# A change to a kernel

A Trainium2 kernel in Tile for eight cores. Each change is traced through the code before it is run; then its result is given, and at the end why.

## The inputs

From the reference program:

~~~python
D_MODEL = 2048
BATCH = 1
SEQ = 256
DEPTH = 1
D_MLSTM = D_MODEL // 2
N_MLSTM_HEADS = 4
DV_HEAD = D_MLSTM // N_MLSTM_HEADS
DQK_HEAD = DV_HEAD // 2
D_QK = N_MLSTM_HEADS * DQK_HEAD
MLSTM_CHUNK = 128
CONV_WIDTH = 4
D_GMLP = D_MODEL - D_MLSTM
N_GMLP_GROUPS = 8
GMLP_GROUP = D_GMLP // N_GMLP_GROUPS
SPATIAL_CHUNK = 128
D_FF = 5632
N_SUBLAYERS = 3
N_MOD = 3
EPS = 1e-6
D_IN = 2 * D_QK + 2 * D_MLSTM + 2 * N_MLSTM_HEADS + 2 * D_GMLP
SPLITS = tuple(np.cumsum([D_QK, D_QK, D_MLSTM, D_MLSTM, N_MLSTM_HEADS, N_MLSTM_HEADS, D_GMLP])[:].tolist())
kernel_name = "hymba_style_mlstm_gmlp_macaron_adaln"
_first_inputs = setup_float32
_narrow_inputs = setup_float32
~~~

The reference program's inputs, by name, type and shape, before any split over the cores:

~~~text
x: bfloat16 [1, 256, 2048]
c: bfloat16 [1, 2048]
w_ada: bfloat16 [1, 2048, 18432]
b_ada: bfloat16 [1, 18432]
g_pre: bfloat16 [1, 3, 2048]
g_post: bfloat16 [1, 3, 2048]
w_ff_gate: bfloat16 [1, 2, 2048, 5632]
w_ff_up: bfloat16 [1, 2, 2048, 5632]
w_ff_down: bfloat16 [1, 2, 5632, 2048]
w_in: bfloat16 [1, 2048, 5128]
conv_w: bfloat16 [1, 4, 1024]
conv_b: bfloat16 [1, 1024]
b_igate: bfloat16 [1, 4]
b_fgate: bfloat16 [1, 4]
g_mhnorm: bfloat16 [1, 4, 256]
gmlp_ln_g: bfloat16 [1, 1024]
gmlp_ln_b: bfloat16 [1, 1024]
w_spatial: bfloat16 [1, 8, 128, 128]
b_spatial: bfloat16 [1, 8, 128]
w_out: bfloat16 [1, 2048, 2048]
~~~

## The kernel

This version passes the check below.

~~~python
import numpy as np
from concourse import mybir
import concourse.bass as bass
BF = mybir.dt.bfloat16
F32 = mybir.dt.float32
AF = mybir.ActivationFunctionType
ALU = mybir.AluOpType
AX = mybir.AxisListType
CORE = ("core_a", "core_b", "hbm")
EPS = 1e-6
GRP = [list(range(8))]
LNEXP = "natural_log_exp_and_others"
GELU = "gelu_apprx_tanh_and_others"
SILU = "silu_and_others"
KSC = 0.25 * 128 ** -0.5
def input_shard_spec():
    return {
        "w_ada": (None, CORE, None),
        "c": (None, CORE),
        "w_ff_gate": (None, None, None, CORE),
        "w_ff_up": (None, None, None, CORE),
        "w_ff_down": (None, None, CORE, None),
        "w_spatial": (None, CORE, None, None),
        "b_spatial": (None, CORE, None),
        "gmlp_ln_g": (None, CORE),
        "gmlp_ln_b": (None, CORE),
        "g_mhnorm": (None, ("core_a", "core_b"), "hbm"),
        "b_igate": (None, ("core_a", "core_b")),
        "b_fgate": (None, ("core_a", "core_b")),
    }
def kernel(tc, ins, outs):
    nc = tc.nc
    with (
        tc.sbuf_pool(name="one", bufs=1) as one,
        tc.sbuf_pool(name="two", bufs=2) as two,
        tc.sbuf_pool(name="ada", bufs=12) as adap,
        tc.psum_pool(name="acc", bufs=3) as accp,
        tc.psum_pool(name="sm", bufs=2) as smp,
    ):
        Kernel(tc, nc, ins, outs, one, two, adap, accp, smp).run()
class Ordered:
    def __init__(self, tc, eng):
        self._tc, self._eng = tc, eng
    def __getattr__(self, name):
        f = getattr(self._eng, name)
        def call(*a, **k):
            return self._tc.keep_in_program_order(f(*a, **k))
        return call
class Engines:
    def __init__(self, tc):
        nc = tc.nc
        self.tensor, self.vector, self.scalar = (Ordered(tc, e) for e in (nc.tensor, nc.vector, nc.scalar))
        self.sync, self.gpsimd, self.inline_tensor = nc.sync, nc.gpsimd, nc.inline_tensor
class Kernel:
    def __init__(self, tc, nc, ins, outs, one, two, adap, accp, smp):
        self.tc, self.nc, self.ins, self.out = tc, Engines(tc), ins, outs[0]
        self.one, self.two, self.adap, self.accp, self.smp = one, two, adap, accp, smp
        self.loads = []
        self.pid = nc.sync.partition_id()
    def mm(self, *a, **k):
        return self.nc.tensor.matmul(*a, **k)
    def tr(self, *a, **k):
        return self.nc.tensor.transpose(*a, **k)
    def act(self, out, in_, func, **k):
        return self.nc.scalar.activation(out, in_, func, **k)
    def table(self, name):
        self.nc.scalar.preload_act_table_set(name)
    def newton_rstd(self, out, in_, scale, steps=3):
        nc = self.nc
        n = out.shape[1]
        I32 = mybir.dt.int32
        x = self.two.tile([128, n], F32, name="nwx", tag=f"nwx{n}")
        y = self.two.tile([128, n], F32, name="nwy", tag=f"nwy{n}")
        t = self.two.tile([128, n], F32, name="nwt", tag=f"nwt{n}")
        nc.vector.tensor_scalar(out=x[:], in0=in_, scalar1=scale, scalar2=EPS, op0=ALU.mult, op1=ALU.add)
        nc.vector.tensor_scalar(out=y[:].bitcast(I32), in0=x[:].bitcast(I32), scalar1=-0.5, scalar2=1597463007.0, op0=ALU.mult, op1=ALU.add)
        for i in range(steps):
            nc.vector.tensor_tensor(t[:], y[:], y[:], op=ALU.mult)
            nc.vector.scalar_tensor_tensor(t[:], t[:], -0.5, x[:], op0=ALU.mult, op1=ALU.mult)
            nc.vector.scalar_tensor_tensor(out if i == steps - 1 else y[:], t[:], 1.5, y[:], op0=ALU.add, op1=ALU.mult)
    def load(self, out, in_, depth=3):
        ins = self.nc.sync.dma_start(out=out, in_=in_)
        if depth and len(self.loads) >= depth:
            self.tc.add_manual_dep(
                ins.ins, self.loads[-depth].ins.name,
                mybir.DependencyInfo(mybir.DependencyClass.Sync, mybir.DependencyReason.DATA),
                reason="limit queued loads",
            )
        self.loads.append(ins)
        return ins
    def bank(self, half):
        return self.accp.tile([128, 512], F32, name=f"acc{half}", tag=f"acc{half}")
    def sm(self, dtype=F32):
        return self.smp.tile([128, 512 if dtype == F32 else 1024], dtype, name="sm", tag="sm")
    def exchange(self, dst, src, pattern, stream):
        with self.tc.collective(replica_groups=GRP, shared_outs=[dst], sems=1, stream=stream) as cc:
            (sem,) = cc.sems
            kind = "rearrange" if "(S p)" in pattern else "repeat"
            cc.remote_dma_broadcast_einops(dst, src, remote_sem=sem, **{kind: pattern})
            cc.wait_inc(sem, 16, acquire=[dst])
    def setup(self):
        nc, one, ins = self.nc, self.one, self.ins
        tab = np.zeros((128, 272), np.float32)
        tab[:, 0:128] = np.eye(128)
        tab[:, 128:256] = np.triu(np.ones((128, 128)))
        for i in range(128):
            tab[i, 256 + i % 16] = 1.0
        self.c_bf = one.tile([128, 2], BF, name="c_bf")
        nc.scalar.dma_start(out=self.c_bf[:], in_=ins["c"][0, :].rearrange("(p k) -> p k", k=2))
        self.ctab = one.tile([128, 272], F32, name="tab")
        nc.sync.dma_start(out=self.ctab[:], in_=nc.inline_tensor(tab, name="ctab")[:, :])
        self.identf = self.ctab[:, 0:128]
        self.U01 = self.ctab[:, 128:256]
        self.ident = one.tile([128, 128], BF, name="ident")
        nc.vector.tensor_copy(self.ident[:], self.ctab[:, 0:128])
        self.gsel = one.tile([128, 16], BF, name="gsel")
        nc.vector.tensor_copy(self.gsel[:], self.ctab[:, 256:272])
        self.ones = one.tile([128, 128], BF, name="ones")
        nc.vector.memset(self.ones[:], 1.0)
        self.eps = one.tile([128, 1], F32, name="eps")
        nc.vector.memset(self.eps[:], EPS)
        self.onec = one.tile([128, 1], F32, name="onec")
        nc.vector.memset(self.onec[:], 1.0)
        self.load_rows()
        self.silc = one.tile([128, 2], BF, name="silc")
        self.act(self.silc[:], self.c_bf[:], AF.Silu)
        self.wgu = one.tile([128, 16, 1408], BF, name="wgu")
        self.wd = one.tile([128, 6, 2048], BF, name="wd")
        nc.gpsimd.memset(self.wd[0:64, 0, :], 0.0)
        self.modT = one.tile([128, 144], F32, name="modT")
        self.der = {}
    def load_rows(self):
        nc, one, ins = self.nc, self.one, self.ins
        b = ins["b_ada"][0, :].rearrange("(q f) -> q f", f=128)
        self.rows1 = one.tile([128, 128], BF, name="rows1")
        nc.scalar.dma_start(out=self.rows1[:], in_=b[0:128, :])
        self.rows2 = one.tile([128, 128], BF, name="rows2")
        nc.scalar.dma_start(out=self.rows2[0:16, :], in_=b[128:144, :])
        nc.scalar.dma_start(out=self.rows2[16:64, :], in_=ins["g_pre"][0].rearrange("s (q f) -> (s q) f", f=128))
        nc.scalar.dma_start(out=self.rows2[64:112, :], in_=ins["g_post"][0].rearrange("s (q f) -> (s q) f", f=128))
    def rows_T(self):
        nc = self.nc
        ps = self.sm(BF)
        self.tr(ps[:, 0:128], self.rows1[:], self.ident[:])
        self.tr(ps[:, 128:240], self.rows2[0:112, :], self.ident[0:112, 0:112])
        self.bT = self.one.tile([128, 240], F32, name="bT")
        nc.vector.tensor_copy(self.bT[:], ps[:, 0:240])
    def ada_load(self, c0, n):
        tiles = []
        for i in range(2 * n):
            t = self.adap.tile([128, 2, 512], BF, name="wada", tag="wada")
            lo = c0 * 1024 + i * 512
            self.load(t[:], self.ins["w_ada"][0, :, lo:lo + 512].rearrange("(p k) c -> p k c", k=2), depth=4)
            tiles.append(t)
        return tiles
    def ada_mm(self, tiles, ps):
        for i, t in enumerate(tiles):
            for j in range(4):
                for k in range(2):
                    self.mm(ps[:, i * 4 + j:i * 4 + j + 1], lhsT=t[:, k, j * 128:(j + 1) * 128],
                                          rhs=self.silc[:, k:k + 1], start=k == 0, stop=k == 1)
    def ada_send(self, c0, n, ps):
        w = n * 8
        src = self.one.tile([128, w], F32, name=f"mods{c0}")
        self.nc.vector.tensor_copy(src[:], ps[:, 0:w])
        dst = self.one.tile([128, 8, w], F32, name=f"modr{c0}")
        self.exchange(dst[:], src[:], "R p f -> S p R f", "M")
        return dst
    def ada_fin(self, c0, n, dst):
        nc, w = self.nc, n * 8
        red = self.one.tile([128, w], F32, name=f"modq{c0}")
        nc.vector.tensor_reduce(red[:], dst[:].rearrange("p r f -> p f r"), axis=AX.X, op=ALU.add)
        nc.vector.tensor_tensor(self.modT[:, c0 * 8:c0 * 8 + w], red[:], self.bT[:, c0 * 8:c0 * 8 + w], op=ALU.add)
    def mods(self, m):
        return self.modT[:, m * 16:(m + 1) * 16]
    def derive_s(self, j):
        t = self.one.tile([128, 16], F32, name=f"s{j}")
        self.nc.vector.scalar_tensor_tensor(t[:], self.mods(j * 3 + 1), 1.0, self.bT[:, 144 + j * 16:160 + j * 16], op0=ALU.add, op1=ALU.mult)
        self.der["s", j] = t
        self.der["sh", j] = self.mods(j * 3)
    def derive_g(self, j, coef):
        t = self.one.tile([128, 16], F32, name=f"gg{j}")
        self.nc.vector.scalar_tensor_tensor(t[:], self.mods(j * 3 + 2), coef, self.bT[:, 192 + j * 16:208 + j * 16], op0=ALU.mult, op1=ALU.mult)
        self.der["gg", j] = t
    def rstd(self, out, in_, scale):
        p, n = out.shape[0], out.shape[1]
        t = self.two.tile([128, 16], F32, name="lnt", tag="lnt")
        self.act(t[:p, :n], in_, AF.Ln, bias=self.eps[:p, :], scale=scale)
        self.act(out, t[:p, :n], AF.Exp, scale=-0.5)
    def load_x(self, half):
        t = self.one.tile([128, 2048], BF, name=f"x{half}", tag=f"x{half}")
        self.load(t[:], self.ins["x"][0, half * 128:(half + 1) * 128, :])
        return t
    def load_res(self):
        t = self.one.tile([32, 2048], BF, name="xown", tag="wgv")
        for h in range(2):
            self.nc.sync.dma_start(out=t[h * 16:(h + 1) * 16, :], in_=self.ins["x"][0, bass.ds(self.pid * 16 + h * 128, 16), :])
        self.xown = t
    def res_T(self):
        nc = self.nc
        ps = self.sm(BF)
        for ft in range(16):
            self.tr(ps[:, ft * 32:(ft + 1) * 32], self.xown[:, ft * 128:(ft + 1) * 128], self.ident[0:32, 0:32])
        self.xres = []
        v = ps[:, 0:512].rearrange("p (f h r) -> p f h r", h=2, r=16)
        for h in range(2):
            t = self.two.tile([128, 16, 16], F32, name=f"xres{h}", tag=f"xres{h}")
            nc.vector.tensor_copy(t[:], v[:, :, h, :])
            self.xres.append(t)
    def h0_ss(self, half, x):
        junk = self.one.tile([128, 2048], BF, name="xn", tag=f"part{half}")
        ss = self.one.tile([128, 1], F32, name=f"ss{half}")
        self.nc.scalar.activation(junk[:], x[:], AF.Square, accum_out=ss[:])
        return ss
    def h0_xn(self, half, x, ss):
        r = self.one.tile([128, 1], F32, name=f"rs{half}")
        self.newton_rstd(r[:], ss[:], 1.0 / 2048)
        xn = self.one.tile([128, 2048], BF, name="xn", tag=f"part{half}")
        self.nc.vector.tensor_scalar(out=xn[:], in0=x[:], scalar1=r[:], scalar2=None, op0=ALU.mult)
        return xn
    def h0_T(self, half, xn):
        xps = []
        for g in range(2):
            ps = self.accp.tile([128, 1024], BF, name=f"acc{half}", tag=f"acc{half}")
            for i in range(8):
                ft = g * 8 + i
                self.tr(ps[:, i * 128:(i + 1) * 128], xn[:, ft * 128:(ft + 1) * 128], self.ident[:])
            xps.append(ps)
        return xps
    def h0_mod(self, half, xps):
        nc = self.nc
        hT = self.one.tile([128, 16, 128], BF, name=f"hT{half}", tag=f"hT{half}")
        s, sh = self.der["s", 0], self.der["sh", 0]
        for ft in range(16):
            src = xps[ft // 8][:, (ft % 8) * 128:(ft % 8 + 1) * 128]
            if ft % 2 == 0:
                nc.vector.tensor_scalar(out=hT[:, ft, :], in0=src, scalar1=s[:, ft:ft + 1], scalar2=sh[:, ft:ft + 1], op0=ALU.mult, op1=ALU.add)
            else:
                nc.scalar.activation(hT[:, ft, :], src, AF.Identity, bias=sh[:, ft:ft + 1], scale=s[:, ft:ft + 1])
        return lambda ft: hT[:, ft, :]
    def load_gu(self, idx, lo=0, hi=16, others=None):
        w = self.wgu
        for ft in range(lo, hi):
            for i, n in enumerate(("w_ff_gate", "w_ff_up")):
                self.load(w[:, ft, i * 704:(i + 1) * 704], self.ins[n][0, idx, ft * 128:(ft + 1) * 128, :], depth=5)
                if others is not None:
                    next(others, None)
        return w
    def load_down(self, idx):
        w = self.wd
        src = self.ins["w_ff_down"][0, idx]
        for j in range(6):
            p0 = 64 if j == 0 else 0
            r0 = 64 + 128 * (j - 1) if j else 0
            for n in range(2):
                self.load(w[p0:128, j, n * 1024:(n + 1) * 1024], src[r0:r0 + 128 - p0, n * 1024:(n + 1) * 1024], depth=4)
        return w
    def gu(self, half, w, hsl, res):
        nc = self.nc
        banks = [self.bank(half) for _ in range(3)]
        for ft in range(16):
            h = hsl(ft)
            for j in range(11):
                o = banks[j // 4][:, (j % 4) * 128:(j % 4 + 1) * 128]
                if len(h.shape) == 3:
                    o = o.rearrange("p (r c) -> p r c", r=8)
                self.mm(o, lhsT=w[:, ft, j * 128:(j + 1) * 128], rhs=h,
                                 start=(ft == 0 and j % 4 == 0), stop=ft == 15, skip_group_check=True)
            yield
        sg = self.two.tile([128, 6, 128], BF, name=f"sg{half}", tag="sg")
        aT = self.two.tile([128, 6, 128], BF, name=f"aT{half}", tag="aT")
        nc.gpsimd.memset(sg[0:64, 0, :], 0.0)
        b0 = banks[0][:].rearrange("p (j c) -> p j c", c=128)
        b1 = banks[1][:].rearrange("p (j c) -> p j c", c=128)
        b2 = banks[2][:].rearrange("p (j c) -> p j c", c=128)
        self.act(sg[64:128, 0:4, :], b0[0:64], AF.Silu)
        self.act(sg[0:64, 1:5, :], b0[64:128], AF.Silu)
        self.act(sg[64:128, 4:6, :], b1[0:64, 0:2], AF.Silu)
        self.act(sg[0:64, 5, :], b1[64:128, 0], AF.Silu)
        nc.vector.tensor_tensor(aT[:, 0:3, :], sg[:, 0:3, :], b1[:, 1:4], op=ALU.mult)
        nc.vector.tensor_tensor(aT[:, 3:6, :], sg[:, 3:6, :], b2[:, 0:3], op=ALU.mult)
        res.append(aT)
    def proj_out(self, half, lhs, rhs, nk):
        nc = self.nc
        part = self.one.tile([128, 2048], BF, name="part", tag=f"part{half}")
        for n in range(4):
            ps = self.bank(half)
            for k in range(nk):
                self.mm(ps[:], lhsT=lhs(k), rhs=rhs(k, n), start=k == 0, stop=k == nk - 1)
            if n % 2 == 0:
                nc.scalar.activation(part[:, n * 512:(n + 1) * 512], ps[:], AF.Copy)
            else:
                nc.vector.tensor_copy(part[:, n * 512:(n + 1) * 512], ps[:])
            yield
        recv = self.one.tile([128, 2048], BF, name="recv", tag=f"x{half}")
        self.exchange(recv[:], part[:], "R (S p) f -> S (R p) f", f"X{half}")
        self.recv[half] = recv
    def down(self, half, wd, aT):
        return self.proj_out(half, lambda k: aT[:, k, :], lambda k, n: wd[:, k, n * 512:(n + 1) * 512], 6)
    def norm(self, half, j):
        nc, two = self.nc, self.two
        recv = self.recv[half]
        ps = self.sm()
        yT = ps[:, 0:256].rearrange("p (f r) -> p f r", r=16)
        ps1, ps2 = self.bank(half), self.bank(half)
        for ft in range(16):
            self.mm(yT[:, ft, :], lhsT=recv[:, ft * 128:(ft + 1) * 128], rhs=self.gsel[:], start=True, stop=True)
        sq = two.tile([128, 16, 16], BF, name="sq", tag="sq")
        nc.scalar.activation(sq[:], yT, AF.Square)
        t = two.tile([128, 16, 16], F32, name="t", tag="nt")
        nc.vector.tensor_tensor(t[:], yT, self.bc(self.der["gg", j]), op=ALU.mult)
        yield
        for ft in range(16):
            self.mm(ps1[:, 0:16], lhsT=self.ones[:], rhs=sq[:, ft, :], start=ft == 0, stop=ft == 15)
        r1 = two.tile([128, 16], F32, name="r1", tag="r1")
        self.rstd(r1[:], ps1[:, 0:16], 1.0 / 2048)
        nc.vector.tensor_tensor(t[:], t[:], self.bcr(r1), op=ALU.mult)
        x1 = two.tile([128, 16, 16], F32, name=f"xres{half}", tag=f"xres{half}")
        if j == 2:
            x1 = two.tile([128, 16, 16], BF, name="xfin", tag="xfin")
        nc.vector.tensor_tensor(x1[:], t[:], self.xres[half][:], op=ALU.add)
        self.xres[half] = x1
        yield
        if j == 2:
            self.final(half, x1)
            return
        sq2 = two.tile([128, 16, 16], BF, name="sq", tag="sq")
        nc.scalar.activation(sq2[:], x1[:], AF.Square)
        u = two.tile([128, 16, 16], F32, name="u", tag="nt")
        nc.vector.tensor_tensor(u[:], x1[:], self.bc(self.der["s", j + 1]), op=ALU.mult)
        for ft in range(16):
            self.mm(ps2[:, 0:16], lhsT=self.ones[:], rhs=sq2[:, ft, :], start=ft == 0, stop=ft == 15)
        r2 = two.tile([128, 16], F32, name="r2", tag="r2")
        self.rstd(r2[:], ps2[:, 0:16], 1.0 / 2048)
        nc.vector.tensor_tensor(u[:], u[:], self.bcr(r2), op=ALU.mult)
        h = two.tile([128, 16, 16], BF, name="h", tag="h")
        nc.vector.tensor_tensor(h[:], u[:], self.bc(self.der["sh", j + 1]), op=ALU.add)
        hT = self.one.tile([128, 8, 256], BF, name=f"hT{half}", tag=f"hT{half}")
        self.exchange(hT[:], h[:].rearrange("p f r -> p (f r)"), "R p f -> S p R f", f"X{half}")
        self.hsl[half] = lambda ft: hT[:, :, ft * 16:(ft + 1) * 16]
        yield
    def bc(self, t):
        return t[:].unsqueeze(2).to_broadcast([128, 16, 16])
    def bcr(self, t):
        return t[:].unsqueeze(1).to_broadcast([128, 16, 16])
    def final(self, half, x1):
        nc = self.nc
        xr = self.one.tile([16, 2048], BF, name="xrow", tag=f"part{half}")
        for g in range(2):
            ps = self.sm(BF)
            for i in range(8):
                self.tr(ps[0:16, i * 128:(i + 1) * 128], x1[:, g * 8 + i, :], self.ident[:])
            if g == 0:
                nc.vector.tensor_copy(xr[:, 0:1024], ps[0:16, :])
            else:
                nc.scalar.activation(xr[:, 1024:2048], ps[0:16, :], AF.Copy)
        o = self.one.tile([128, 2048], BF, name="orow", tag=f"x{half}")
        self.exchange(o[:], xr[:], "R p f -> S (R p) f", f"X{half}")
        nc.sync.dma_start(out=self.out[0, half * 128:(half + 1) * 128, :], in_=o[:])
    def mixer_loads(self):
        nc, one, ins, pid = self.nc, self.one, self.ins, self.pid
        w = ins["w_in"]
        hd = pid // 2
        win = {}
        for name, off in (("q", hd * 128), ("k", hd * 128 + 512), ("v", pid * 128 + 1024), ("gv", pid * 128 + 4104),
                          ("o", pid * 128 + 2048), ("u", pid * 128 + 3080)):
            t = one.tile([128, 16, 128], BF, name=f"w{name}", tag=f"w{name}")
            for kh in range(2):
                self.load(t[:, kh * 8:(kh + 1) * 8, :], w[0, kh * 1024:(kh + 1) * 1024, bass.ds(off, 128)].rearrange("(k p) c -> p k c", p=128))
            win[name] = t
        self.win = win
    def mixer_params(self):
        nc, one, ins, pid = self.nc, self.one, self.ins, self.pid
        w = ins["w_in"]
        hd = pid // 2
        g = one.tile([128, 16, 8], BF, name="wgate")
        nc.sync.dma_start(out=g[:], in_= w[0, :, 3072:3080].rearrange("(k p) c -> p k c", p=128))
        yield
        self.wgate = g
        pm = np.zeros((8, 128, 24), np.float32)
        for r in range(8):
            pm[r, :, 0:8] = (np.arange(8) // 2 == r // 2) / 256.0
            pm[r, :, 8 + r // 2] = 1.0
        self.pm = one.tile([128, 24], F32, name="pm")
        nc.sync.dma_start(out=self.pm[:], in_=nc.inline_tensor(pm, name="pmtab")[bass.ds(pid, 1), :, :].rearrange("o p f -> (o p) f"))
        yield
        self.prow = one.tile([16, 128], BF, name="prow")
        for h in range(2):
            nc.sync.dma_start(out=self.prow[h * 4:h * 4 + 4, :], in_=ins["conv_w"][0, :, bass.ds(hd * 128 + h * 512, 128)])
            yield
            nc.sync.dma_start(out=self.prow[8 + h:9 + h, :], in_=ins["conv_b"][:, bass.ds(hd * 128 + h * 512, 128)])
            yield
        nc.sync.dma_start(out=self.prow[10:11, :], in_=ins["gmlp_ln_g"][:, :])
        yield
        nc.sync.dma_start(out=self.prow[11:12, :], in_=ins["g_mhnorm"][0])
        yield
        self.lnb = one.tile([128, 128], BF, name="lnb")
        nc.sync.dma_start(out=self.lnb[:], in_=ins["gmlp_ln_b"][0:1, :].to_broadcast([128, 128]))
        yield
        self.bsp = one.tile([1, 128], BF, name="bsp")
        nc.sync.dma_start(out=self.bsp[:], in_=ins["b_spatial"][0])
        yield
        self.wsp = one.tile([128, 128], BF, name="wsp")
        nc.sync.dma_start(out=self.wsp[:], in_=ins["w_spatial"][0, 0])
        yield
        self.gbias = one.tile([128, 2], BF, name="gbias")
        nc.sync.dma_start(out=self.gbias[:, 0:1], in_=ins["b_igate"][0:1, :].to_broadcast([128, 1]))
        yield
        nc.sync.dma_start(out=self.gbias[:, 1:2], in_=ins["b_fgate"][0:1, :].to_broadcast([128, 1]))
        yield
    def load_wout(self):
        self.wout = self.one.tile([128, 2, 2048], BF, name="wout")
        for h in range(2):
            self.load(self.wout[:, h, :], self.ins["w_out"][0, bass.ds(self.pid * 128 + h * 1024, 128), :])
    def mixer_prep(self):
        nc, one = self.nc, self.one
        gsel = one.tile([128, 2, 16], F32, name="gsel2")
        tmp = one.tile([128, 16, 4], F32, name="gtmp")
        gselb = one.tile([128, 2, 16], BF, name="gselb")
        for i in range(2):
            nc.vector.tensor_tensor(tmp[:], self.wgate[:, :, i * 4:i * 4 + 4], self.pm[:, 8:12].unsqueeze(1).to_broadcast([128, 16, 4]), op=ALU.mult)
            nc.vector.tensor_reduce(gsel[:, i, :], tmp[:], axis=AX.X, op=ALU.add)
        nc.vector.tensor_copy(gselb[:], gsel[:])
        self.gselb = gselb
        self.gb = one.tile([128, 2], F32, name="gb")
        nc.vector.tensor_copy(self.gb[:], self.gbias[:])
        ps = self.sm(BF)
        self.tr(ps[:, 0:12], self.prow[0:12, :], self.ident[0:12, 0:12])
        self.prT = one.tile([128, 16], F32, name="prT")
        nc.vector.tensor_copy(self.prT[:, 0:12], ps[:, 0:12])
        self.gmh = one.tile([128, 1], F32, name="gmh")
        nc.vector.tensor_scalar(out=self.gmh[:], in0=self.prT[:, 11:12], scalar1=0.5, scalar2=None, op0=ALU.mult)
        self.diag = one.tile([128, 10, 128], BF, name="diag")
        for i in range(10):
            nc.vector.tensor_scalar(out=self.diag[:, i, :], in0=self.ident[:], scalar1=self.prT[:, i:i + 1], scalar2=None, op0=ALU.mult)
        self.Usc = one.tile([128, 128], F32, name="Usc")
        nc.vector.tensor_scalar(out=self.Usc[:], in0=self.U01, scalar1=KSC, scalar2=None, op0=ALU.mult)
        self.tr(ps[:, 128:256], self.wsp[:], self.ident[:])
        self.WT = one.tile([128, 128], BF, name="WT")
        nc.vector.tensor_tensor(self.WT[:], ps[:, 128:256], self.U01, op=ALU.mult)
        ps2 = self.sm()
        self.mm(ps2[:, 0:128], lhsT=self.lnb[:], rhs=self.WT[:], start=True, stop=False)
        self.mm(ps2[:, 0:128], lhsT=self.ones[0:1, :], rhs=self.bsp[:], start=False, stop=True)
        self.Kc = one.tile([128, 128], F32, name="Kc")
        nc.vector.tensor_copy(self.Kc[:], ps2[:, 0:128])
        self.qk = [one.tile([128, 2, 131], BF, name=f"qk{h}") for h in range(2)]
        nc.vector.memset(self.qk[0][:, :, 0:3], 0.0)
        self.zero = one.tile([128, 1], F32, name="zero")
        nc.vector.memset(self.zero[:], 0.0)
        self.mprev = [self.zero, None]
        self.state = None
    def mix(self, half):
        nc, two, one = self.nc, self.two, self.one
        hsl = self.hsl[half]
        def T(name, dt=F32, n=128):
            return one.tile([128, n], dt, name=f"{name}{half}", tag=f"m_{name}{half if name in ('gu', 'og', 'gv') else ''}")
        def proj(bank, slot, w):
            o = bank[:, slot * 128:(slot + 1) * 128]
            for ft in range(16):
                lhsT = self.gselb[:, w, ft:ft + 1].to_broadcast([128, 128]) if isinstance(w, int) else w[:, ft, :]
                self.mm(o.rearrange("p (r c) -> p r c", r=8), lhsT=lhsT, rhs=hsl(ft),
                                 start=ft == 0, stop=ft == 15)
            return o
        b1, b2 = self.bank(half), self.bank(half)
        fg = proj(b1, 0, 1)
        ig = proj(b1, 1, 0)
        yield
        az = T("az")
        nc.scalar.activation(az[:], fg, AF.Abs, bias=self.gb[:, 1:2])
        self.act(az[:], az[:], AF.Exp, scale=-1.0)
        l1 = T("l1")
        self.act(l1[:], az[:], AF.Ln, bias=self.onec[:])
        mn = T("mn")
        nc.vector.tensor_scalar(out=mn[:], in0=fg, scalar1=self.gb[:, 1:2], scalar2=0.0, op0=ALU.add, op1=ALU.min)
        bcum = T("bcum")
        nc.vector.tensor_tensor_scan(bcum[:], mn[:], l1[:], 0.0, op0=ALU.add, op1=ALU.subtract)
        g = T("g")
        nc.vector.scalar_tensor_tensor(g[:], ig, self.gb[:, 0:1], bcum[:], op0=ALU.add, op1=ALU.subtract)
        mu = T("mu")
        nc.vector.tensor_tensor_scan(mu[:], g[:], g[:], self.mprev[half][:], op0=ALU.max, op1=ALU.max)
        gd = T("gd")
        gcol = T("gcol", n=1)
        nc.vector.tensor_tensor(gd[:], g[:], self.identf, op=ALU.mult)
        nc.vector.tensor_reduce(gcol[:], gd[:], axis=AX.X, op=ALU.add)
        qk = self.qk[half]
        if half == 1:
            nc.vector.tensor_copy(qk[:, :, 0:3], self.qk[0][:, :, 128:131])
        proj(b1, 2, self.win["q"])
        yield
        proj(b1, 3, self.win["k"])
        nc.vector.tensor_copy(qk[:, :, 3:131], b1[:, 256:512].rearrange("p (a c) -> p a c", a=2))
        P = T("P")
        nc.vector.tensor_scalar(out=P[:], in0=mu[:], scalar1=gcol[:], scalar2=0.0, op0=ALU.subtract, op1=ALU.max)
        self.act(P[:], P[:], AF.Exp, scale=-1.0)
        emt = T("emt")
        nc.vector.tensor_tensor(emt[:], bcum[:], mu[:], op=ALU.add)
        if half == 0:
            mp = one.tile([128, 1], F32, name="mprev1")
            nc.vector.tensor_copy(mp[:], emt[:, 127:128])
            self.mprev[1] = mp
            ecol = one.tile([128, 1], F32, name="ecol")
            nc.vector.tensor_copy(ecol[:], P[:, 127:128])
        else:
            isc = T("isc")
            self.act(isc[:], mu[:], AF.Exp, bias=self.mprev[1][:], scale=-1.0)
        self.act(emt[:], emt[:], AF.Exp, scale=-1.0)
        nc.vector.tensor_tensor(P[:], P[:], self.Usc[:], op=ALU.mult)
        self.table(GELU)
        yield
        v = proj(b2, 0, self.win["v"])
        vT = T("vT", BF)
        nc.scalar.activation(vT[:], v, AF.Copy)
        yield
        cv = self.sm()
        for i in range(2):
            for jj in range(4):
                self.mm(cv[:, i * 128:(i + 1) * 128], lhsT=self.diag[:, i * 4 + jj, :], rhs=qk[:, i, jj:jj + 128], start=jj == 0, stop=False)
            self.mm(cv[:, i * 128:(i + 1) * 128], lhsT=self.diag[:, 8 + i, :], rhs=self.ones[:], start=False, stop=True)
        th = T("th", n=256)
        self.act(th[:], cv[:, 0:256], AF.Tanh, scale=0.5)
        qkc = T("qkc", BF, n=256)
        nc.vector.scalar_tensor_tensor(qkc[:], th[:], 1.0, cv[:, 0:256], op0=ALU.add, op1=ALU.mult)
        qc, kc = qkc[:, 0:128], qkc[:, 128:256]
        gv = proj(b2, 1, self.win["gv"])
        gvT = T("gvT", BF)
        self.act(gvT[:], gv, AF.Gelu_apprx_tanh)
        yield
        o = proj(b2, 2, self.win["o"])
        og = T("og")
        self.act(og[:], o, AF.Tanh, scale=0.5)
        tp = self.sm(BF)
        self.tr(tp[:, 0:128], vT[:], self.ident[:])
        if half == 0:
            self.tr(tp[:, 256:384], kc, self.ident[:])
        self.tr(tp[:, 128:256], gvT[:], self.ident[:])
        b3 = self.bank(half)
        self.mm(b3[:, 0:128], lhsT=kc, rhs=qc, start=True, stop=True)
        vr = T("vr", BF)
        nc.vector.tensor_copy(vr[:], tp[:, 0:128])
        SP = T("SP", BF)
        nc.vector.tensor_tensor(SP[:], b3[:, 0:128], P[:], op=ALU.mult)
        if half == 0:
            kr = T("kr", BF)
            nc.vector.tensor_copy(kr[:], tp[:, 256:384])
            ve = T("ve", BF, n=256)
            nc.vector.tensor_scalar(out=ve[:, 0:128], in0=vr[:], scalar1=ecol[:], scalar2=None, op0=ALU.mult)
            nc.vector.tensor_scalar(out=ve[:, 128:256], in0=self.ones[:], scalar1=ecol[:], scalar2=None, op0=ALU.mult)
        else:
            qs = T("qs", BF)
            nc.vector.scalar_tensor_tensor(qs[:], isc[:], KSC, qc, op0=ALU.mult, op1=ALU.mult)
        gvr = T("gv", BF)
        nc.vector.tensor_copy(gvr[:], tp[:, 128:256])
        st = T("st", n=6)
        bn = T("bn", n=6)
        mv = T("mv", n=2)
        nc.vector.bn_stats(bn[:], gvr[:])
        nc.vector.bn_aggr(mv[:], bn[:])
        nc.vector.tensor_scalar(out=st[:, 0:1], in0=mv[:, 0:1], scalar1=0.125, scalar2=None, op0=ALU.mult)
        nc.vector.scalar_tensor_tensor(st[:, 1:2], mv[:, 0:1], mv[:, 0:1], mv[:, 1:2], op0=ALU.mult, op1=ALU.add)
        nc.vector.tensor_scalar(out=st[:, 1:2], in0=st[:, 1:2], scalar1=0.125, scalar2=None, op0=ALU.mult)
        yield
        u = proj(b2, 3, self.win["u"])
        gu = T("gu")
        self.act(gu[:], u, AF.Gelu_apprx_tanh)
        last = half == 0
        self.mm(b3[:, 256:384], lhsT=self.ones[:], rhs=SP[:], start=True, stop=last)
        if half == 1:
            self.mm(b3[:, 256:384], lhsT=self.state[:, 128:256], rhs=qs[:], start=False, stop=True)
        self.mm(b3[:, 128:256], lhsT=vr[:], rhs=SP[:], start=True, stop=last)
        if half == 1:
            self.mm(b3[:, 128:256], lhsT=self.state[:, 0:128], rhs=qs[:], start=False, stop=True)
        if half == 0:
            stp = self.sm()
            self.mm(stp[:, 0:256], lhsT=kr[:], rhs=ve[:], start=True, stop=True)
            self.state = one.tile([128, 256], BF, name="state")
            nc.scalar.activation(self.state[:], stp[:, 0:256], AF.Copy)
        D = T("D")
        nc.scalar.activation(D[:], b3[:, 256:384], AF.Abs)
        nc.vector.tensor_tensor(D[:], D[:], emt[:], op=ALU.max)
        nc.vector.reciprocal(D[:], D[:])
        hm = T("hm")
        nc.vector.tensor_tensor(hm[:], b3[:, 128:256], D[:], op=ALU.mult)
        hsq = T("hsq", BF)
        nc.vector.tensor_tensor(hsq[:], hm[:], hm[:], op=ALU.mult)
        yield
        self.mm(b3[:, 384:385], lhsT=hsq[:], rhs=self.ones[:, 0:1], start=True, stop=True)
        nc.vector.tensor_scalar(out=st[:, 2:6], in0=self.pm[:, 8:12], scalar1=b3[:, 384:385], scalar2=1.0 / 256, op0=ALU.mult, op1=ALU.mult)
        sr = T("sr", n=48)
        srv = sr[:].rearrange("p (r f) -> p r f", f=6)
        self.exchange(srv, st[:], "R p f -> S p R f", f"S{half}")
        nc.vector.scalar_tensor_tensor(hm[:], og[:], 1.0, hm[:], op0=ALU.add, op1=ALU.mult)
        nc.vector.tensor_scalar(out=hm[:], in0=hm[:], scalar1=self.gmh[:], scalar2=None, op0=ALU.mult)
        yield
        agg = T("agg", n=6)
        nc.vector.tensor_reduce(agg[:], srv.rearrange("p r f -> p f r"), axis=AX.X, op=ALU.add)
        mean = agg[:, 0:1]
        rr = T("rr", n=2)
        nc.vector.scalar_tensor_tensor(rr[:, 0:1], mean, mean, agg[:, 1:2], op0=ALU.mult, op1=ALU.subtract, reverse1=True)
        hj = T("hj", n=4)
        nc.vector.scalar_tensor_tensor(hj[:], agg[:, 2:6], 1.0, self.pm[:, 8:12], op0=ALU.mult, op1=ALU.mult, accum_out=rr[:, 1:2])
        rs = T("rs", n=2)
        self.newton_rstd(rs[:], rr[:], 1.0, steps=2)
        vn = T("vn", BF)
        nc.vector.tensor_scalar(out=vn[:], in0=gvr[:], scalar1=mean, scalar2=rs[:, 0:1], op0=ALU.subtract, op1=ALU.mult)
        rb = T("rb")
        nc.scalar.activation(rb[:], self.identf, AF.Copy, scale=rs[:, 1:2])
        b4 = self.bank(half)
        self.mm(b4[:, 0:128], lhsT=vn[:], rhs=self.WT[:], start=True, stop=True)
        self.mm(b4[:, 128:256], lhsT=self.onesf[:], rhs=rb[:], start=True, stop=True)
        hz = one.tile([128, 2, 128], BF, name=f"hz{half}")
        nc.vector.tensor_tensor(hz[:, 0, :], hm[:], b4[:, 128:256], op=ALU.mult)
        z = T("z")
        nc.vector.scalar_tensor_tensor(z[:], b4[:, 0:128], self.prT[:, 10:11], self.Kc[:], op0=ALU.mult, op1=ALU.add)
        nc.vector.tensor_tensor(hz[:, 1, :], z[:], gu[:], op=ALU.mult)
        self.hz[half] = hz
        yield
    def outproj(self, half):
        hz = self.hz[half]
        return self.proj_out(half, lambda k: hz[:, k, :], lambda k, n: self.wout[:, k, n * 512:(n + 1) * 512], 2)
    def run(self):
        nc = self.nc
        self.recv, self.hsl, self.hz = [None, None], [None, None], [None, None]
        go = lambda g: [None for _ in g]
        step = lambda g, n=1: [next(g) for _ in range(n)]
        self.setup()
        self.onesf = self.one.tile([128, 128], F32, name="onesf")
        nc.vector.memset(self.onesf[:], 1.0)
        xA = self.load_x(0)
        a0 = self.ada_load(0, 2)
        xB = self.load_x(1)
        a0 += self.ada_load(2, 2)
        wgu, wd = self.wgu, self.wd
        self.load_gu(0, 0, 4)
        self.load_res()
        self.load_gu(0, 4, 16, others=self.mixer_params())
        self.load_down(0)
        a1 = self.ada_load(4, 6)
        self.mixer_loads()
        self.load_wout()
        ps0 = self.sm()
        ssA = self.h0_ss(0, xA)
        self.ada_mm(a0[:4], ps0)
        xnA = self.h0_xn(0, xA, ssA)
        ssB = self.h0_ss(1, xB)
        self.rows_T()
        xpA = self.h0_T(0, xnA)
        xnB = self.h0_xn(1, xB, ssB)
        self.ada_mm(a0[4:], ps0[:, 16:])
        m0 = self.ada_send(0, 4, ps0)
        xpB = self.h0_T(1, xnB)
        self.ada_fin(0, 4, m0)
        self.derive_s(0)
        hA = self.h0_mod(0, xpA)
        hB = self.h0_mod(1, xpB)
        aA, aB = [], []
        gA, gB = self.gu(0, wgu, hA, aA), self.gu(1, wgu, hB, aB)
        for ft in range(16):
            next(gA)
            if ft >= 4 and ft % 3:
                next(gB)
            if ft == 8:
                self.res_T()
        go(gA)
        step(gB, 5)
        go(self.down(0, wd, aA[0]))
        go(gB)
        self.table(LNEXP)
        ps1 = self.sm()
        self.ada_mm(a1, ps1)
        m1 = self.ada_send(4, 6, ps1)
        self.mixer_prep()
        dB = self.down(1, wd, aB[0])
        step(dB, 3)
        self.ada_fin(4, 6, m1)
        self.derive_g(0, 0.5)
        self.derive_s(1)
        go(dB)
        a2 = self.ada_load(10, 6)
        self.load_gu(1)
        self.load_down(1)
        a3 = self.ada_load(16, 2)
        go(self.norm(0, 0))
        go(self.norm(1, 0))
        mA, mB = self.mix(0), self.mix(1)
        step(mA, 7)
        self.table(LNEXP)
        step(mB)
        step(mA)
        step(mB, 5)
        step(mA)
        ps2 = self.sm()
        self.ada_mm(a2, ps2)
        m2 = self.ada_send(10, 6, ps2)
        step(mB)
        self.table(LNEXP)
        go(self.outproj(0))
        step(mB)
        self.ada_fin(10, 6, m2)
        self.derive_g(1, 1.0)
        self.derive_s(2)
        go(self.norm(0, 1))
        step(mB)
        go(self.outproj(1))
        aA, aB = [], []
        gA = self.gu(0, wgu, self.hsl[0], aA)
        nB = self.norm(1, 1)
        for ft in range(16):
            next(gA)
            if ft in (7, 9, 11):
                next(nB)
        go(nB)
        self.table(SILU)
        go(gA)
        gB = self.gu(1, wgu, self.hsl[1], aB)
        step(gB, 12)
        ps3 = self.sm()
        self.ada_mm(a3, ps3)
        m3 = self.ada_send(16, 2, ps3)
        step(gB, 4)
        go(gB)
        self.table(LNEXP)
        go(self.down(0, wd, aA[0]))
        self.ada_fin(16, 2, m3)
        self.derive_g(2, 0.5)
        dB = self.down(1, wd, aB[0])
        step(dB, 3)
        go(self.norm(0, 2))
        go(dB)
        go(self.norm(1, 2))
~~~

## The check

Each version is built for the chip and then run in the instruction-level simulator with its race detector on. The run must end, and the outputs must be finite and agree with the reference within bounds. A version can fail by a data race, a semaphore race, a deadlock, NaN or inf, wrong values, a read of memory that it has not written, or a refusal by the build. The simulator fills memory that was never written with NaN and refuses most reads of bytes that still belong to an earlier tile. Tile gives a tile its slot at its first write; tiles of one tag take their slots in the order in which the code first writes them, while other ready work may be reordered; a deadlock over slots is found when the kernel is built.

## Change 1, to the kernel above

~~~diff
--- before.py
+++ after.py
@@ -90,6 +90,8 @@
         return ins
     def bank(self, half):
         return self.accp.tile([128, 512], F32, name=f"acc{half}", tag=f"acc{half}")
+    def bank_bf(self, half):
+        return self.accp.tile([128, 1024], BF, name=f"acc{half}", tag=f"acc{half}")
     def sm(self, dtype=F32):
         return self.smp.tile([128, 512 if dtype == F32 else 1024], dtype, name="sm", tag="sm")
     def exchange(self, dst, src, pattern, stream):
@@ -138,9 +140,8 @@
         nc.scalar.dma_start(out=self.rows2[0:16, :], in_=b[128:144, :])
         nc.scalar.dma_start(out=self.rows2[16:64, :], in_=ins["g_pre"][0].rearrange("s (q f) -> (s q) f", f=128))
         nc.scalar.dma_start(out=self.rows2[64:112, :], in_=ins["g_post"][0].rearrange("s (q f) -> (s q) f", f=128))
-    def rows_T(self):
+    def rows_T(self, ps):
         nc = self.nc
-        ps = self.sm(BF)
         self.tr(ps[:, 0:128], self.rows1[:], self.ident[:])
         self.tr(ps[:, 128:240], self.rows2[0:112, :], self.ident[0:112, 0:112])
         self.bT = self.one.tile([128, 240], F32, name="bT")
@@ -162,7 +163,7 @@
     def ada_send(self, c0, n, ps):
         w = n * 8
         src = self.one.tile([128, w], F32, name=f"mods{c0}")
-        self.nc.vector.tensor_copy(src[:], ps[:, 0:w])
+        self.nc.scalar.activation(src[:], ps[:, 0:w], AF.Copy)
         dst = self.one.tile([128, 8, w], F32, name=f"modr{c0}")
         self.exchange(dst[:], src[:], "R p f -> S p R f", "M")
         return dst
@@ -218,21 +219,16 @@
         xn = self.one.tile([128, 2048], BF, name="xn", tag=f"part{half}")
         self.nc.vector.tensor_scalar(out=xn[:], in0=x[:], scalar1=r[:], scalar2=None, op0=ALU.mult)
         return xn
-    def h0_T(self, half, xn):
-        xps = []
-        for g in range(2):
-            ps = self.accp.tile([128, 1024], BF, name=f"acc{half}", tag=f"acc{half}")
-            for i in range(8):
-                ft = g * 8 + i
-                self.tr(ps[:, i * 128:(i + 1) * 128], xn[:, ft * 128:(ft + 1) * 128], self.ident[:])
-            xps.append(ps)
-        return xps
+    def h0_T(self, banks, xn):
+        for ft in range(16):
+            self.tr(banks[ft % 2][:, (ft // 2) * 128:(ft // 2 + 1) * 128], xn[:, ft * 128:(ft + 1) * 128], self.ident[:])
+        return banks
     def h0_mod(self, half, xps):
         nc = self.nc
         hT = self.one.tile([128, 16, 128], BF, name=f"hT{half}", tag=f"hT{half}")
         s, sh = self.der["s", 0], self.der["sh", 0]
         for ft in range(16):
-            src = xps[ft // 8][:, (ft % 8) * 128:(ft % 8 + 1) * 128]
+            src = xps[ft % 2][:, (ft // 2) * 128:(ft // 2 + 1) * 128]
             if ft % 2 == 0:
                 nc.vector.tensor_scalar(out=hT[:, ft, :], in0=src, scalar1=s[:, ft:ft + 1], scalar2=sh[:, ft:ft + 1], op0=ALU.mult, op1=ALU.add)
             else:
@@ -240,9 +236,10 @@
         return lambda ft: hT[:, ft, :]
     def load_gu(self, idx, lo=0, hi=16, others=None):
         w = self.wgu
-        for ft in range(lo, hi):
+        for ft in range(lo, hi, 2):
             for i, n in enumerate(("w_ff_gate", "w_ff_up")):
-                self.load(w[:, ft, i * 704:(i + 1) * 704], self.ins[n][0, idx, ft * 128:(ft + 1) * 128, :], depth=5)
+                self.load(w[:, ft:ft + 2, i * 704:(i + 1) * 704],
+                          self.ins[n][0, idx, ft * 128:(ft + 2) * 128, :].rearrange("(k p) c -> p k c", p=128), depth=3)
                 if others is not None:
                     next(others, None)
         return w
@@ -438,6 +435,7 @@
         self.tr(ps[:, 128:256], self.wsp[:], self.ident[:])
         self.WT = one.tile([128, 128], BF, name="WT")
         nc.vector.tensor_tensor(self.WT[:], ps[:, 128:256], self.U01, op=ALU.mult)
+        yield
         ps2 = self.sm()
         self.mm(ps2[:, 0:128], lhsT=self.lnb[:], rhs=self.WT[:], start=True, stop=False)
         self.mm(ps2[:, 0:128], lhsT=self.ones[0:1, :], rhs=self.bsp[:], start=False, stop=True)
@@ -449,6 +447,7 @@
         nc.vector.memset(self.zero[:], 0.0)
         self.mprev = [self.zero, None]
         self.state = None
+        yield
     def mix(self, half):
         nc, two, one = self.nc, self.two, self.one
         hsl = self.hsl[half]
@@ -461,10 +460,9 @@
                 self.mm(o.rearrange("p (r c) -> p r c", r=8), lhsT=lhsT, rhs=hsl(ft),
                                  start=ft == 0, stop=ft == 15)
             return o
-        b1, b2 = self.bank(half), self.bank(half)
+        b1 = self.bank(half)
         fg = proj(b1, 0, 1)
         ig = proj(b1, 1, 0)
-        yield
         az = T("az")
         nc.scalar.activation(az[:], fg, AF.Abs, bias=self.gb[:, 1:2])
         self.act(az[:], az[:], AF.Exp, scale=-1.0)
@@ -482,13 +480,15 @@
         gcol = T("gcol", n=1)
         nc.vector.tensor_tensor(gd[:], g[:], self.identf, op=ALU.mult)
         nc.vector.tensor_reduce(gcol[:], gd[:], axis=AX.X, op=ALU.add)
+        yield
         qk = self.qk[half]
         if half == 1:
             nc.vector.tensor_copy(qk[:, :, 0:3], self.qk[0][:, :, 128:131])
-        proj(b1, 2, self.win["q"])
-        yield
-        proj(b1, 3, self.win["k"])
-        nc.vector.tensor_copy(qk[:, :, 3:131], b1[:, 256:512].rearrange("p (a c) -> p a c", a=2))
+        b2 = self.bank(half)
+        proj(b2, 0, self.win["q"])
+        yield
+        proj(b2, 1, self.win["k"])
+        nc.vector.tensor_copy(qk[:, :, 3:131], b2[:, 0:256].rearrange("p (a c) -> p a c", a=2))
         P = T("P")
         nc.vector.tensor_scalar(out=P[:], in0=mu[:], scalar1=gcol[:], scalar2=0.0, op0=ALU.subtract, op1=ALU.max)
         self.act(P[:], P[:], AF.Exp, scale=-1.0)
@@ -507,7 +507,9 @@
         nc.vector.tensor_tensor(P[:], P[:], self.Usc[:], op=ALU.mult)
         self.table(GELU)
         yield
+        b2 = self.bank(half)
         v = proj(b2, 0, self.win["v"])
+        gv = proj(b2, 1, self.win["gv"])
         vT = T("vT", BF)
         nc.scalar.activation(vT[:], v, AF.Copy)
         yield
@@ -521,13 +523,11 @@
         qkc = T("qkc", BF, n=256)
         nc.vector.scalar_tensor_tensor(qkc[:], th[:], 1.0, cv[:, 0:256], op0=ALU.add, op1=ALU.mult)
         qc, kc = qkc[:, 0:128], qkc[:, 128:256]
-        gv = proj(b2, 1, self.win["gv"])
         gvT = T("gvT", BF)
         self.act(gvT[:], gv, AF.Gelu_apprx_tanh)
         yield
-        o = proj(b2, 2, self.win["o"])
-        og = T("og")
-        self.act(og[:], o, AF.Tanh, scale=0.5)
+        b2 = self.bank(half)
+        o = proj(b2, 0, self.win["o"])
         tp = self.sm(BF)
         self.tr(tp[:, 0:128], vT[:], self.ident[:])
         if half == 0:
@@ -559,7 +559,9 @@
         nc.vector.scalar_tensor_tensor(st[:, 1:2], mv[:, 0:1], mv[:, 0:1], mv[:, 1:2], op0=ALU.mult, op1=ALU.add)
         nc.vector.tensor_scalar(out=st[:, 1:2], in0=st[:, 1:2], scalar1=0.125, scalar2=None, op0=ALU.mult)
         yield
-        u = proj(b2, 3, self.win["u"])
+        u = proj(b2, 1, self.win["u"])
+        og = T("og")
+        self.act(og[:], o, AF.Tanh, scale=0.5)
         gu = T("gu")
         self.act(gu[:], u, AF.Gelu_apprx_tanh)
         last = half == 0
@@ -637,29 +639,32 @@
         a1 = self.ada_load(4, 6)
         self.mixer_loads()
         self.load_wout()
-        ps0 = self.sm()
+        ps0 = self.bank(0)
         ssA = self.h0_ss(0, xA)
         self.ada_mm(a0[:4], ps0)
         xnA = self.h0_xn(0, xA, ssA)
         ssB = self.h0_ss(1, xB)
-        self.rows_T()
-        xpA = self.h0_T(0, xnA)
+        self.rows_T(self.bank_bf(0))
+        xpA = self.h0_T([self.bank_bf(1), self.bank_bf(1)], xnA)
         xnB = self.h0_xn(1, xB, ssB)
         self.ada_mm(a0[4:], ps0[:, 16:])
         m0 = self.ada_send(0, 4, ps0)
-        xpB = self.h0_T(1, xnB)
+        xpB = self.h0_T([self.sm(BF), self.sm(BF)], xnB)
         self.ada_fin(0, 4, m0)
         self.derive_s(0)
         hA = self.h0_mod(0, xpA)
         hB = self.h0_mod(1, xpB)
         aA, aB = [], []
         gA, gB = self.gu(0, wgu, hA, aA), self.gu(1, wgu, hB, aB)
+        prep = self.mixer_prep()
         for ft in range(16):
             next(gA)
             if ft >= 4 and ft % 3:
                 next(gB)
             if ft == 8:
                 self.res_T()
+            if ft in (11, 14):
+                next(prep)
         go(gA)
         step(gB, 5)
         go(self.down(0, wd, aA[0]))
@@ -668,7 +673,6 @@
         ps1 = self.sm()
         self.ada_mm(a1, ps1)
         m1 = self.ada_send(4, 6, ps1)
-        self.mixer_prep()
         dB = self.down(1, wd, aB[0])
         step(dB, 3)
         self.ada_fin(4, 6, m1)
~~~

### Trace

1. The diff, in order.
 - `bank_bf`: new helper, a `[128, 1024]` BF tile under tag `acc{half}` (2 KiB per partition).
 - `rows_T(ps)`: PSUM tile handed in, no longer `sm`.
 - `ada_send`: the PSUM copy moves from VectorE to ScalarE.
 - `h0_T` / `h0_mod`: two banks handed in, index `ft % 2`, column `ft // 2`.
 - `load_gu`: step 2 over `ft`, DMA of `[128, 2, 704]`, depth 3; `next(others, None)` still once per DMA.
 - `mixer_prep`: two `yield`s, now a generator.
 - `mix`: q,k / v,gv / o,u each get a bank; the first yield, `gv` and `og` move.
 - `run`: `ps0`, `rows_T`, `xpA`, `xpB` change tags; `mixer_prep` is driven from the gu loop at `ft in (11, 14)` and its old call goes.

2. PSUM slots. Tag `acc0` has 3 slots, `acc1` 3, `sm` 2, one bank each: 8 banks, as many as exist. `bank_bf` is 1024 × 2 = 2048 bytes, exactly one bank. Startup: `ps0` is acc0 slot 0, the rows tile acc0 slot 1, `xpA` acc1 slots 0 and 1, `xpB` both `sm` slots. `gu(0)` first-writes three acc0 tiles at its first trip, needing `ps0` and the rows tile back. Their last readers are the `ada_send` activation and the `bT` copy, both written earlier. `gu(1)` starts at `ft = 4` and needs `xpA` back, released by `h0_mod(0)`, also earlier. No cycle here.

3. `sm` after startup: does anything want a slot before `xpB` is released? The next users are `res_T` at `ft == 8`, then `prep` at 11 and 14. `h0_mod(1)` precedes the loop and reads both `xpB` tiles for the last time. At 11 prep's `ps` is taken, at 14 `ps2`; `res_T`'s tile was last read by its `xres` copies. Closed.

4. `h0_T` and `h0_mod` indices. `ft = 0`: bank 0, columns 0:128; `ft = 7`: bank 1, columns 384:512; `ft = 15`: bank 1, columns 896:1024. The reader uses `xps[ft % 2]` and the same columns. Even `ft` go to VectorE from bank 0, odd to ScalarE from bank 1, so the engines use different banks. Each transpose output is 128 contiguous bf16 columns starting on a 4-byte boundary, the form the Trainium skill's PSUM page says lands at its own addresses. These bf16 transposes never accumulate, so clearing the bank's bits harms nothing.

5. `ada_send` on ScalarE: ScalarE may read PSUM and write F32 to SBUF. `ps0` is written in columns 0:16 by `a0[:4]` and 16:32 by `a0[4:]`; `w = 4 * 8 = 32`. All read columns are written.

6. `load_gu` data path. The destination `w[:, ft:ft + 2, ...]` is `[128, 2, 704]` with partitions in dim 0; the source `(k p) c -> p k c` gives `[128, 2, 704]`. Row `ft*128 + k*128 + p` lands at `w[p, ft + k]`, as before. `range(0, 4, 2)` covers 0 to 3, `range(4, 16, 2)` covers 4 to 15, and the whole call covers 16. The weights are complete.

7. The side effect in that loop: `next(others, None)` is what issues the parameter DMAs. Are there still enough calls? Previously `range(4, 16)` gave 12 trips × 2 = 24 calls. Now `range(4, 16, 2)` gives trips 4, 6, 8, 10, 12, 14: 6 × 2 = 12 calls. The yields of `mixer_params`, counted in order: `wgate` 1; `pm` 2; for `h = 0`, `conv_w` 3 and `conv_b` 4; for `h = 1`, 5 and 6; `gmlp_ln_g` 7; `g_mhnorm` 8; `lnb` 9; `bsp` 10; `wsp` 11; `gbias[:, 0:1]` 12; `gbias[:, 1:2]` 13. The n-th `next` runs up to the n-th yield. The 12th call issues `ins["b_igate"]` into column 0 and stops there. The line `nc.sync.dma_start(out=self.gbias[:, 1:2], in_=ins["b_fgate"]...)` lies between yields 12 and 13 and is never executed.

8. Is the generator drained elsewhere? It is made inline as `others=self.mixer_params()` and no name keeps it. `load_gu(0, 0, 4)` and `load_gu(1)` pass no `others`. No other line writes `gbias`. Attribute assignments all precede yield 12, so Python raises nothing; `self.wgate`, `self.pm` and the rest exist.

9. Who reads column 1? `mixer_prep` runs `nc.vector.tensor_copy(self.gb[:], self.gbias[:])` over `[128, 2]`, before its first yield, so at `ft == 11`. The tile has its own tag `gbias` in a one-buffer pool, first written by the column-0 DMA, so the slot exists but 2 bytes per partition at column 1 were never written. The read is certain on every schedule and every core. Those bytes hold the NaN fill. Unstopped, the value goes to `gb[:, 1:2]`, the bias of the `Abs` activation and the operand of `mn` in `mix`, then to `bcum`, `g`, `mu`, and the outputs.

10. `mixer_prep` as a generator: two `next` calls, at 11 and 14, run everything up to the final `yield`, including `self.mprev` and `self.state`. Only an empty tail remains. Its other operands are the loads up to yield 11, all issued. On the tensor queue it sits among gu matmuls, and its loads depend on no later compute. Nothing further there.

11. `mix` banks for one half: b1 slot 0, q/k slot 1, v/gv slot 2, o/u slot 0 again, after `az`, `mn` and `g` have read b1; b3 takes slot 1 after the `qk` copy; b4 takes slot 2 after `vT` and `gvT`. Each release precedes the reuse in the code. `u`'s `start` clears bits over the bank of `o`, but `o`'s group is finished and only bits are cleared, as the skill's PSUM page states, so `og` still reads sound data. The yields remain nine, matching `7+1+1` for `mA` and `1+5+1+1+1` for `mB`.

12. Weighing. Slot, bank and index changes hold up. One fault is certain: halving the trips of `load_gu` leaves 12 calls for 13 parameter loads, so `b_fgate` never arrives. It is first met at the `gb` copy, a read of never-written SBUF. The alternative label is the NaN that follows from it; the root event and the earliest one is the unwritten read, so that is the forecast, with NaN as the second choice.

Verdict before the run: it reads memory that it has not written, or goes out of bounds (chance of passing: 3 in 100).

### Result

The version read memory that it had not written, or went out of bounds.

~~~text
concourse.bass_interp.WorkerFailure: Worker process crashed during simulation: 1 (exit code 1), 2 (exit code 1), 3 (exit code 1), 4 (exit code 1), 5 (exit code 1), 6 (exit code 1), 7 (exit code 1), 8 (exit code 1)
Worker 1 raised RuntimeError: Attempt to read data for sbuf tensor gbias_195 (id: 37) accessed memory that's partially uninitialized
(The other workers' errors are in this exception's `raised`, and on stderr.)
~~~

## Trying a fix

Step 7 found it: 12 calls of `next(others, None)` meet 13 yields, so the `b_fgate` DMA is never issued. The message's `gbias_195` is the tile whose column 1 stays unwritten when `mixer_prep` copies it, as step 9 says. Draining `others` after the loop makes every parameter load run.

~~~diff
--- before.py
+++ after.py
@@ -243,4 +243,7 @@
                 if others is not None:
                     next(others, None)
+        if others is not None:
+            for _ in others:
+                pass
         return w
     def load_down(self, idx):
~~~

The drain runs the 13th segment, so both columns of `gbias` are written before `mixer_prep` copies them at `ft == 11`. The DMA joins the sync queue before `load_down(0)` and waits on no compute; tiles and space totals stay the same. The other two calls of `load_gu` pass no generator. What remains is a hidden second fault in the regrouped PSUM banks or the moved prep, where the slot order and the nine yields of `mix` hold. Chance of passing: 90 in 100.

The patched version passed the check.

The run confirms that the drain after the loop in `load_gu` lets the last parameter load run, and the race detector found nothing; the patched version was not run on a chip. The patch cures the fault. It adds no wait and keeps every part of the change. Another place to mend is `run`, where the generator could be given a name and run to its end after `load_gu(0, 4, 16, ...)`.

## Why change 1 failed

The rule is that bytes never written are not read; it comes from the check's text and the message. In the passing kernel these lines were protected by a surplus: 24 calls against 13 yields.

The result on a chip would be wrong as well (not run): `gb[:, 1:2]` is the forget-gate bias in `mix`, and leftover SBUF bytes would take the place of `b_fgate` in the result.

The trace in hindsight. The forecast was right. Step 7 decided it, and its recount of calls and yields holds. Step 9 placed the first bad read at the `gb` copy, which fits the message. The pass of the patched version settles, for the simulator, the bank reuse of steps 2, 3 and 11 and the new indices of steps 4 and 6, since it keeps them.

To carry over. When a change alters the trip count of a loop that also advances a generator with `next(others, None)`, count the calls against the generator's yields, or see that it is drained afterwards; a shortfall of calls raises nothing, with or without the default, and the default `None` also silences the surplus that the passing kernel has.
